# A change to a kernel

A Trainium2 kernel in Tile. Each change is traced through the code before it is run; then its result is given, and at the end why.

## The inputs

From the reference program:

~~~python
D_MODEL = 1024
BATCH = 1
SEQ = 512
DEPTH = 1
HQ_A = 8
HKV_A = 2
DH_A = 64
WINDOW = 128
BLOCK_A = 128
H_B = 4
DK_B = 128
DV_B = 256
GK_RANK = 16
GATE_NORMALIZER = 16.0
CHUNK_B = 64
SUB_B = 16
D_FF = 2816
CONV_W = 3
EPS = 1e-6
QA_W = HQ_A * DH_A
KVA_W = HKV_A * DH_A
QKB_W = H_B * DK_B
VB_W = H_B * DV_B
SPLITS = (QA_W, KVA_W, KVA_W, QKB_W, QKB_W, VB_W, VB_W, GK_RANK, D_MODEL, D_MODEL)
IN_W = QA_W + 2 * KVA_W + 2 * QKB_W + 2 * VB_W + GK_RANK + 2 * D_MODEL
kernel_name = "hybrid_swa_sink_gla_convffn"
_drawn_inputs = setup_inputs
def setup_inputs(seed: int = 0) -> dict:
    key = jax.random.key(seed)
    ks = jax.random.split(key, 17)
    nrm = lambda k, shape, scale: jax.random.normal(k, shape, jnp.float32) * scale
    return {
        "x": nrm(ks[0], (BATCH, SEQ, D_MODEL), 1.0),
        "ln_mix_g": 1.0 + nrm(ks[1], (DEPTH, D_MODEL), 0.05),
        "w_in": nrm(ks[2], (DEPTH, D_MODEL, IN_W), D_MODEL ** -0.5),
        "q_norm_g": 1.0 + nrm(ks[3], (DEPTH, DH_A), 0.05),
        "k_norm_g": 1.0 + nrm(ks[4], (DEPTH, DH_A), 0.05),
        "sinks": nrm(ks[5], (DEPTH, HQ_A), 1.0),
        "w_gk_up": nrm(ks[6], (DEPTH, GK_RANK, QKB_W), GK_RANK ** -0.5),
        "b_gk": nrm(ks[7], (DEPTH, QKB_W), 0.1),
        "gla_norm_g": 1.0 + nrm(ks[8], (DEPTH, DV_B), 0.05),
        "w_branch_a": nrm(ks[9], (DEPTH, QA_W, D_MODEL), QA_W ** -0.5),
        "w_branch_b": nrm(ks[10], (DEPTH, VB_W, D_MODEL), VB_W ** -0.5),
        "w_out": nrm(ks[11], (DEPTH, D_MODEL, D_MODEL), D_MODEL ** -0.5),
        "ln_ffn_g": 1.0 + nrm(ks[12], (DEPTH, D_MODEL), 0.05),
        "w_ffn_in": nrm(ks[13], (DEPTH, D_MODEL, 2 * D_FF), D_MODEL ** -0.5),
        "conv_w": nrm(ks[14], (DEPTH, CONV_W, D_FF), CONV_W ** -0.5),
        "conv_b": nrm(ks[15], (DEPTH, D_FF), 0.02),
        "w_ffn_out": nrm(ks[16], (DEPTH, D_FF, D_MODEL), D_FF ** -0.5),
    }
def setup_inputs(seed=0):
    import zlib
    import numpy as np
    out = dict(_drawn_inputs(seed))
    spreads = {}
    factors = {'q_norm_g': 8.0,
     'k_norm_g': 8.0,
     'sinks': 63.576,
     'b_gk': 3.686,
     'gla_norm_g': 3.405,
     'conv_b': 5.548}
    for name, (base, spread) in spreads.items():
        noise = np.random.default_rng([zlib.crc32(name.encode()), seed]).standard_normal(out[name].shape)
        drawn = base * np.exp(spread * noise) if base else spread * noise
        out[name] = jnp.asarray(drawn.astype(out[name].dtype))
    for name, factor in factors.items():
        out[name] = (out[name] * factor).astype(out[name].dtype)
    return out
~~~

## The kernel

This version passes the check below.

~~~python
from contextlib import ExitStack, contextmanager
import concourse.bass as bass
import concourse.tile as tile
from concourse import mybir
from concourse.masks import make_identity
from concourse._compat import with_exitstack
F32 = mybir.dt.float32
F32R = mybir.dt.float32r
U32 = mybir.dt.uint32
AF = mybir.ActivationFunctionType
ALU = mybir.AluOpType
AX = mybir.AxisListType.X
P = 128
S = 512
D = 1024
NB = S // P
KT = D // P
HQ, HKV, DH = 8, 2, 64
HB, DK, DV = 4, 128, 256
RANK = 16
FF = 2816
NF = FF // P
EPS = 1e-6
O_QA, O_KA, O_QB, O_KB, O_VB, O_RB, O_GK, O_GA, O_GB = 0, 512, 768, 1280, 1792, 2816, 3840, 3856, 4880
STAGES = (32, 8, 2, 1)
NEG = -1.0e30
WARM = 8
@with_exitstack
def hybrid_trunk(ctx: ExitStack, tc: tile.TileContext, x, ln_mix_g, w_in, q_norm_g, k_norm_g, sinks, w_gk_up,
                 b_gk, gla_norm_g, w_branch_a, w_branch_b, w_out, ln_ffn_g, w_ffn_in, conv_w, conv_b, w_ffn_out,
                 out):
    nc = tc.nc
    x, out = x[0], out[0]
    w_in, w_a, w_b, w_o, w_fi, w_fo = (w[0] for w in (w_in, w_branch_a, w_branch_b, w_out, w_ffn_in, w_ffn_out))
    const = ctx.enter_context(tc.tile_pool(name="const", bufs=1))
    wpool = ctx.enter_context(tc.tile_pool(name="wpool", bufs=1))
    apool = ctx.enter_context(tc.tile_pool(name="apool", bufs=1))
    tpool = ctx.enter_context(tc.tile_pool(name="tpool", bufs=1))
    psum = ctx.enter_context(tc.tile_pool(name="psum", bufs=1, space=bass.MemoryType.PSUM))
    uid = [0]
    def nm(s):
        uid[0] += 1
        return f"{s}_{uid[0]}"
    def ctile(shape, name, dt=F32):
        return const.tile(shape, dt, tag=name, name=name)
    def slot(name, dt=F32):
        return apool.tile([P, 2048], dt, tag="slot", name=nm(name), bufs=10)
    def tmp(shape, name, dt=F32):
        n = 1
        for d in shape[1:]:
            n *= d
        tag, size, bufs = ("t0", 16, 12) if n <= 16 else ("t2", 514, 8) if n <= 514 else ("t4", 1040, 3)
        t = tpool.tile([P, size], dt, tag=tag, name=nm(name), bufs=bufs)[0:shape[0], 0:n]
        if len(shape) == 4:
            return t.rearrange("p (a b c) -> p a b c", a=shape[1], b=shape[2])
        return v3(t, shape[1]) if len(shape) == 3 else t
    def bank(name="ps"):
        return psum.tile([P, 512], F32, tag="ps", name=nm(name), bufs=8)
    def v3(ap, a):
        return ap.rearrange("p (a b) -> p a b", a=a)
    def order(ins):
        return tc.keep_in_program_order(ins)
    def matmul(ps, lhsT, rhs, start, stop):
        order(nc.tensor.matmul(ps, lhsT, rhs, start=start, stop=stop))
    def transpose(ps, src, idn):
        order(nc.tensor.transpose(ps, src, idn))
    @contextmanager
    def in_order():
        traced = nc.cur_bb.bb.instructions
        first = len(traced)
        yield
        prev = {}
        for ins in traced[first:]:
            if ins.engine in prev:
                tc.add_manual_dep(ins, prev[ins.engine], mybir.DependencyInfo(
                    mybir.DependencyClass.NoSync, mybir.DependencyReason.DATA), reason="in_order")
            prev[ins.engine] = ins.name
    clock, streams, done, last = [0.0], [], set(), {}
    def step(s):
        try:
            s[0] = clock[0] + next(s[1])
        except StopIteration:
            streams.remove(s)
    def tick(us):
        clock[0] += us
        for s in list(streams):
            if s[0] <= clock[0]:
                step(s)
    def spawn(gen):
        streams.append([clock[0], gen])
        return streams[-1]
    def drain(s):
        while s in streams:
            step(s)
    xs = [slot("x01"), slot("x23")]
    xt = [v3(xs[b // 2], 2)[:, b % 2, :] for b in range(NB)]
    nc.sync.dma_start(xt[0], x[0:P, :])
    mix_rows, mix_row = tmp([KT, P], "mix_rows"), tmp([1, D], "mix_row")
    nc.sync.dma_start(mix_rows, ln_mix_g[0].rearrange("(k p) -> k p", p=P))
    nc.sync.dma_start(mix_row, ln_mix_g)
    ident = ctile([P, P], "ident")
    make_identity(nc, ident)
    neghalf = ctile([P, 16], "neghalf")
    nc.vector.memset(neghalf, -0.5)
    ones = tmp([1, P], "ones")
    nc.vector.memset(ones, 1.0)
    nc.scalar.activation(tmp([P, 16], "table"), neghalf, AF.Square)
    ps = bank("warm")
    for _ in range(WARM):
        matmul(ps[:, 0:P], ident, ident, True, True)
    mix_g = ctile([P, KT], "mix_g")
    r_col, r_row = ctile([P, NB], "r_col"), ctile([P, S], "r_row")
    ps = bank()
    transpose(ps[:, 0:KT], mix_rows[0:KT, 0:P], ident[0:KT, 0:KT])
    nc.vector.tensor_copy(mix_g, ps[:, 0:KT])
    R_CW, R_CB, R_BG, R_GN, R_Q, R_K, NR = 0, 66, 88, 92, 94, 95, 96
    prm = ctile([P, NR], "prm")
    sink = ctile([P, HQ], "sink")
    mask = {}
    def load_params():
        rows = tmp([P, P], "prm_rows")
        nc.sync.dma_start(rows[R_CW:R_CB, :], conv_w[0].rearrange("w (j p) -> (w j) p", p=P))
        nc.sync.dma_start(rows[R_CB:R_BG, :], conv_b[0].rearrange("(j p) -> j p", p=P))
        nc.sync.dma_start(rows[R_BG:R_GN, :], b_gk[0].rearrange("(j p) -> j p", p=P))
        nc.sync.dma_start(rows[R_GN:R_Q, :], gla_norm_g[0].rearrange("(j p) -> j p", p=P))
        for i in range(2):
            nc.sync.dma_start(rows[R_Q:R_K, i * DH:(i + 1) * DH], q_norm_g)
            nc.sync.dma_start(rows[R_K:NR, i * DH:(i + 1) * DH], k_norm_g)
        nc.sync.dma_start(sink, sinks.broadcast_to([P, HQ]))
        return rows
    def params(rows):
        ps = bank()
        transpose(ps[:, 0:NR], rows[0:NR, :], ident[0:NR, 0:NR])
        nc.vector.tensor_copy(prm, ps[:, 0:NR])
        nc.vector.tensor_scalar_mul(prm[:, R_Q:R_K], prm[:, R_Q:R_K], DH ** -0.5)
    def make_masks():
        low = ctile([P, P], "low")
        nc.gpsimd.memset(low, 1.0)
        nc.gpsimd.affine_select(out=low, in_=low, compare_op=ALU.is_ge, fill=0.0, base=0, pattern=[[-1, P]],
                                channel_multiplier=1)
        upp = ctile([P, P], "upp")
        nc.gpsimd.memset(upp, 1.0)
        nc.gpsimd.affine_select(out=upp, in_=upp, compare_op=ALU.is_ge, fill=0.0, base=0, pattern=[[1, P]],
                                channel_multiplier=-1)
        slow = ctile([P, P], "slow")
        nc.gpsimd.memset(slow, 1.0)
        nc.gpsimd.affine_select(out=slow, in_=slow, compare_op=ALU.is_ge, fill=0.0, base=-1, pattern=[[-1, P]],
                                channel_multiplier=1)
        for L in STAGES:
            per = 4 if L > 1 else 2
            ng = P // (per * L)
            m = ctile([P, per - 1, ng], f"smask{L}")
            nc.gpsimd.memset(m, 1.0)
            for j in range(per - 1):
                nc.gpsimd.affine_select(out=m[:, j, :], in_=m[:, j, :], compare_op=ALU.is_ge, fill=0.0, base=-j * L,
                                        pattern=[[-per * L, ng]], channel_multiplier=1)
                nc.gpsimd.affine_select(out=m[:, j, :], in_=m[:, j, :], compare_op=ALU.is_ge, fill=0.0,
                                        base=(j + 1) * L - 1, pattern=[[per * L, ng]], channel_multiplier=-1)
            mask[L] = m
        mask.update(low=low, upp=upp, slow=slow)
    units, chunks = [], []
    def unit(loads, shape):
        units.append((loads, shape, []))
        return len(units) - 1
    def chunk(u, sl, shape, mm):
        chunks.append((u, sl, shape, mm))
    loaded = {}
    def load(u):
        if u in loaded or u >= len(units):
            return
        loads, shape, _ = units[u]
        n = shape[0] * shape[1]
        t = wpool.tile([P, 2048], F32, tag="raw", name=nm("raw"), bufs=3)[:, :n]
        t = t.rearrange("p (a b) -> p a b", a=shape[0])
        for dst, src in loads:
            nc.sync.dma_start(t[:, :, dst[0]:dst[1]], src)
        loaded[u] = t
    split, o1 = {}, []
    def do_split(i):
        if i not in split and i < len(chunks):
            run(split_steps(i))
    def split_steps(i):
        u, sl, shape, _ = chunks[i]
        for uu in range(u, u + 3 if i > 1 else 2):
            load(uu)
        n = shape[0] * shape[1]
        src = loaded[u][:, sl[0], sl[1]]
        if i in o1:
            t = slot("wo1", F32R)
            h, l = t[:, 0:n], t[:, D:D + n]
        else:
            h = wpool.tile([P, 1088], F32R, tag="wh", name=nm("wh"), bufs=4)[:, :n]
            l = wpool.tile([P, 1088], F32R, tag="wl", name=nm("wl"), bufs=4)[:, :n]
        split[i] = h, l = [t.rearrange("p (a b) -> p a b", a=shape[0]) for t in (h, l)]
        half = shape[0] // 2 if i < 2 else shape[0]
        for k in range(0, shape[0], half):
            k = slice(k, k + half)
            nc.scalar.copy(h[:, k], src[:, k])
            nc.vector.tensor_sub(l[:, k], src[:, k], h[:, k].bitcast(F32))
            yield
    def mm3(ps, lh, ll, rh, rl, first, last):
        matmul(ps, lh, rh, first, False)
        matmul(ps, lh, rl, False, False)
        matmul(ps, ll, rh, False, last)
    def rstd(ss, n, scale, name, r=None):
        t = tmp([P, n], name + "_v")
        nc.vector.tensor_scalar(t, ss, scale, EPS, ALU.mult, ALU.add)
        r = tmp([P, n], name + "_r") if r is None else r
        nc.gpsimd.tensor_tensor(r, t, neghalf[:, 0:n], ALU.pow)
        return r
    def act_pair(tag):
        h = apool.tile([P, KT, S], F32R, tag=tag + "h", name=nm(tag + "h"), bufs=1)
        l = apool.tile([P, KT, S], F32R, tag=tag + "l", name=nm(tag + "l"), bufs=1)
        return h, l
    def norm(src, gain, out):
        ss = tmp([P, 1], "nss")
        nc.scalar.activation(out, src, AF.Square, accum_out=ss)
        r = rstd(ss, 1, 1.0 / D, "n")
        nc.vector.scalar_tensor_tensor(out, src, r, gain, ALU.mult, ALU.mult)
    def mix_steps(b):
        tok = slice(b * P, (b + 1) * P)
        H, L = (t[:, :, tok] for t in hT)
        pss = []
        for half in range(2):
            w = slice(half * 512, (half + 1) * 512)
            if b > 0:
                nc.vector.tensor_tensor(xg[b % 2][:, w], xt[b][:, w], mix_g_rows[half], ALU.mult)
                yield
            pss.append(bank())
            for i in range(4):
                c = slice((4 * half + i) * P, (4 * half + i + 1) * P)
                transpose(pss[half][:, i * P:(i + 1) * P], (xg[b % 2] if b else xt[b])[:, c], ident)
            yield
        for half in range(2):
            if b > 0:
                ks = slice(4 * half, 4 * half + 4)
                nc.scalar.copy(H[:, ks, :], v3(pss[half], 4))
                nc.vector.tensor_sub(L[:, ks, :], v3(pss[half], 4), H[:, ks, :].bitcast(F32))
            else:
                for i in range(4):
                    k = 4 * half + i
                    ps, g = pss[half][:, i * P:(i + 1) * P], mix_g[:, k:k + 1]
                    nc.scalar.mul(H[:, k, :], ps, g)
                    nc.vector.scalar_tensor_tensor(L[:, k, :], ps, g, H[:, k, :].bitcast(F32), ALU.mult, ALU.subtract)
            yield
    def mix_norm(b):
        ss = tmp([P, 1], "nss")
        nc.scalar.activation(tmp([P, D], "t4a"), xt[b], AF.Square, accum_out=ss)
        rstd(ss, 1, 1.0 / D, "n", r_col[:, b:b + 1])
    def transpose_steps(h, H, L, b):
        pss = [bank() for _ in range(2)]
        dst = [(slice(None), slice(4 * half, 4 * half + 4), slice(b * P, (b + 1) * P)) for half in range(2)]
        for half, ps in enumerate(pss):
            for i in range(4):
                k = 4 * half + i
                transpose(ps[:, i * P:(i + 1) * P], h[:, k * P:(k + 1) * P], ident)
        yield
        for d, ps in zip(dst, pss):
            nc.scalar.copy(H[d], v3(ps, 4))
            yield
        for d, ps in zip(dst, pss):
            nc.vector.tensor_sub(L[d], v3(ps, 4), H[d].bitcast(F32))
            yield
    def run(steps):
        for _ in steps:
            pass
    hT = act_pair("act")
    st = {}
    def tok_major(act, key, ncols, kts, first, last, evac):
        def mm(i):
            H, L = act()
            if first:
                st[key] = [bank() for _ in range(NB)]
            wh, wl = split[i]
            for j, k in enumerate(kts):
                for b in range(NB):
                    sl = (slice(None), k, slice(b * P, (b + 1) * P))
                    f, l_ = first and j == 0, last and j == len(kts) - 1
                    ps = st[key][b][:, 0:ncols]
                    mm3(ps, H[sl], L[sl], wh[:, j, :], wl[:, j, :], f, l_)
                    if l_:
                        evac(b, ps)
                    tick(3 * ncols / 2400)
            if last:
                done.add(key)
        return mm
    def col_major(act, kt, evac, ncol=1, toks=None):
        def mm(i):
            H, L = act()
            wh, wl = split[i]
            for c in range(ncol):
                ps = bank()
                for t0, t1 in toks or ((0, S),):
                    for k in range(kt):
                        w = slice(c * P, (c + 1) * P)
                        mm3(ps[:, t0:t1], wh[:, k, w], wl[:, k, w], H[:, k, t0:t1], L[:, k, t0:t1], k == 0,
                            k == kt - 1)
                        if k == kt - 1 and t1 == S:
                            evac(c, ps)
                        tick(3 * (t1 - t0) / 2400)
        return mm
    def win(c0, c1, k0=0, k1=KT, w=w_in):
        return w.rearrange("(k p) c -> p k c", p=P)[:, k0:k1, c0:c1]
    act_h = lambda: hT
    zk = slot("zk")[:, 0:NB * 272].rearrange("p (a b) -> p a b", a=NB)
    for u2 in range(2):
        u = unit([((0, 256), win(O_KA, O_QB, 4 * u2, 4 * u2 + 4)),
                  ((256, 272), win(O_GK, O_GA, 4 * u2, 4 * u2 + 4))], (4, 272))
        chunk(u, (slice(0, 4), slice(0, 272)), (4, 272), None)
    def kvg(b, half):
        ps = st["kvg", b] if half else bank()[:, 0:272]
        st["kvg", b] = ps
        wh, wl = split[half]
        for k in range(4):
            sl = (slice(None), 4 * half + k, slice(b * P, (b + 1) * P))
            mm3(ps, hT[0][sl], hT[1][sl], wh[:, k, :], wl[:, k, :], half + k == 0, half + k == 4)
        if half:
            nc.vector.tensor_scalar_mul(zk[:, b, :], ps, r_col[:, b:b + 1])
    def tok_group(act, key, w, c0, evac):
        for u2 in range(2):
            u = unit([((0, 512), win(c0, c0 + 512, 4 * u2, 4 * u2 + 4, w))], (4, 512))
            for c in range(2):
                k0 = 4 * u2 + 2 * c
                chunk(u, (slice(2 * c, 2 * c + 2), slice(0, 512)), (2, 512),
                      tok_major(act, key, 512, (k0, k0 + 1), k0 == 0, k0 == 6, evac))
    def col_group(act, w, c0, ntile, evac):
        for j in range(0, ntile, 2):
            u = unit([((0, 256), win(c0 + j * P, c0 + (j + 2) * P, 0, KT, w))], (KT, 256))
            for c in range(2):
                chunk(u, (slice(0, KT), slice(c * P, (c + 1) * P)), (KT, P),
                      col_major(act, KT, lambda _, ps, j=j + c: evac(j, ps)))
    zqs = []
    def zq(b):
        if not zqs:
            zqs.append(v3(slot("zq"), NB))
        return zqs[0][:, b, :]
    tok_group(act_h, "qa", w_in, O_QA, lambda b, ps: nc.scalar.mul(zq(b), ps, r_col[:, b:b + 1]))
    qk = []
    def qk_evac(which):
        def f(j, ps):
            if not qk:
                qk.extend(v3(slot("qk"), 2 * HB) for _ in range(2))
            for pair in range(2):
                o, t = qk[pair][:, HB * which + j, :], slice(256 * pair, 256 * pair + 256)
                if which == 0:
                    nc.vector.scalar_tensor_tensor(o, ps[:, t], DK ** -0.5, r_row[:, t], ALU.mult, ALU.mult)
                else:
                    nc.vector.tensor_tensor(o, ps[:, t], r_row[:, t], ALU.mult)
        return f
    col_group(act_h, w_in, O_QB, HB, qk_evac(0))
    col_group(act_h, w_in, O_KB, HB, qk_evac(1))
    vb_s = []
    def vb(b):
        if not vb_s:
            vb_s.extend((slot("vb01"), slot("vb23")))
        return v3(vb_s[b // 2], 2)[:, b % 2, :]
    for half in range(2):
        tok_group(act_h, f"vb{half}", w_in, O_VB + 512 * half,
                  lambda b, ps, half=half: nc.scalar.mul(vb(b)[:, half * 512:(half + 1) * 512], ps, r_col[:, b:b + 1]))
    gates = {}
    def gate(which, j):
        key = (which, j // 4)
        if key not in gates:
            gates[key] = v3(slot(f"gate{which}"), 4)
        return gates[key][:, j % 4, :]
    def gate_evac(which):
        def f(j, ps):
            nc.vector.tensor_tensor(gate(which, j), ps, r_row, ALU.mult)
        return f
    col_group(act_h, w_in, O_GA, KT, gate_evac("a"))
    yaT, ybT, mT, h2T = [], [], [], []
    n_a = len(chunks)
    for j in range(0, KT, 4):
        u = unit([((0, 512), win(j * P, (j + 4) * P, 0, 4, w_a))], (4, 512))
        for c in range(2):
            def evac_a(c2, ps, j=j + 2 * c):
                g = gate("a", j + c2)
                nc.vector.tensor_tensor(g, ps, g, ALU.mult)
            chunk(u, (slice(0, 4), slice(c * 256, (c + 1) * 256)), (4, 256), col_major(lambda: yaT, 4, evac_a, 2))
    col_group(act_h, w_in, O_GB, KT, gate_evac("b"))
    n_rb0 = len(chunks)
    def rb_evac(half):
        def f(b, ps):
            y = vb(b)[:, half * 512:(half + 1) * 512]
            s = tmp([P, 512], "t2a")
            r = r_col[:, b:b + 1]
            nc.scalar.activation(s, ps, AF.Sigmoid, scale=r)
            nc.vector.scalar_tensor_tensor(s, ps, r, s, ALU.mult, ALU.mult)
            nc.vector.tensor_tensor(y, y, s, ALU.mult)
        return f
    for half in range(2):
        tok_group(act_h, f"rb{half}", w_in, O_RB + 512 * half, rb_evac(half))
    n_rb = len(chunks)
    class Halves:
        def __init__(self, pair):
            self.pair = pair
        def __getitem__(self, sl):
            p, k, t = sl
            return self.pair[k // 4][p, k % 4, t]
    def evac_b(j, ps):
        if not mT:
            for n in ("mh", "ml"):
                mT.append([v3(slot(n, F32R), 4) for _ in range(2)])
        H, L = (m[j // 4][:, j % 4, :] for m in mT)
        g = gate("b", j)
        nc.vector.tensor_tensor(g, ps, g, ALU.mult)
        nc.vector.tensor_tensor(g, g, gate("a", j), ALU.add)
        nc.scalar.copy(H, g)
        nc.vector.tensor_sub(L, g, H.bitcast(F32))
    def branch_first(i):
        if i < n_rb + 3:
            return
        pss = [bank() for _ in range(4)]
        for half in range(2):
            if half:
                drain(busy["yb"])
            H, L = ybT[half]
            for c, ps in enumerate(pss):
                wh, wl = split[n_rb + c]
                for k in range(4):
                    kk = 4 * half + k
                    mm3(ps, wh[:, kk, :], wl[:, kk, :], H[:, k, :], L[:, k, :], kk == 0, kk == KT - 1)
                    tick(3 * S / 2400)
                if half:
                    evac_b(c, ps)
    act_y = lambda: (Halves([ybT[0][0], ybT[1][0]]), Halves([ybT[0][1], ybT[1][1]]))
    for j in range(0, KT, 2):
        u = unit([((0, 256), win(j * P, (j + 2) * P, 0, KT, w_b))], (KT, 256))
        for c in range(2):
            chunk(u, (slice(0, KT), slice(c * P, (c + 1) * P)), (KT, P), branch_first if j < 4 else
                  col_major(act_y, KT, lambda _, ps, j=j + c: evac_b(j, ps)))
    x1s = []
    def x1(b):
        return v3(x1s[b // 2], 2)[:, b % 2, :]
    act_m = lambda: (Halves(mT[0]), Halves(mT[1]))
    def out_evac(b, ps):
        y = x1(b)[:, 0:512]
        nc.vector.tensor_tensor(y, ps, y, ALU.add)
    tok_group(act_m, "o0", w_o, 0, out_evac)
    n_o0 = len(chunks)
    for u2 in range(2):
        u = unit([((0, 512), win(512, 1024, 4 * u2, 4 * u2 + 4, w_o))], (4, 512))
        for c in range(2):
            o1.append(len(chunks))
            def mm_o1(i, end=len(o1) == 4):
                if not end:
                    return
                H, L = act_m()
                for b in range(NB):
                    ps = bank()
                    for k in range(KT):
                        wh, wl = (t[:, k % 2, :] for t in split[o1[k // 2]])
                        sl = (slice(None), k, slice(b * P, (b + 1) * P))
                        mm3(ps, H[sl], L[sl], wh, wl, k == 0, k == KT - 1)
                        if b and k == 5:
                            run(transpose_steps(h, h2T[0], h2T[1], b - 1))
                    y = x1(b)[:, 512:1024]
                    nc.vector.tensor_tensor(y, ps, y, ALU.add)
                    h = tmp([P, D], "h2")
                    norm(x1(b), st["g2"], h)
                    do_split(i + 1 + b)
                st["h2"] = h
            chunk(u, (slice(2 * c, 2 * c + 2), slice(0, 512)), (2, 512), mm_o1)
    n_o = len(chunks)
    gT_s = []
    def gT(j):
        while len(gT_s) <= j // 4:
            gT_s.append(v3(slot("gT"), 4))
        return gT_s[j // 4][:, j % 4, :]
    conv = {}
    def evac_fa(j, ps):
        a = tmp([P, S + 2], "conva")
        nc.gpsimd.memset(a[:, 0:2], 0.0)
        nc.scalar.copy(a[:, 2:S + 2], ps)
        t = tmp([P, S], "t2a")
        col = lambda w: prm[:, R_CW + w * NF + j:R_CW + w * NF + j + 1]
        nc.scalar.activation(t, ps, AF.Identity, bias=prm[:, R_CB + j:R_CB + j + 1], scale=col(2))
        nc.vector.scalar_tensor_tensor(t, a[:, 1:S + 1], col(1), t, ALU.mult, ALU.add)
        nc.vector.scalar_tensor_tensor(t, a[:, 0:S], col(0), t, ALU.mult, ALU.add)
        nc.scalar.activation(t, t, AF.Silu)
        conv[j] = t
    def evac_fu(j, ps):
        nc.vector.tensor_tensor(gT(j), conv.pop(j), ps, ALU.mult)
    act_h2 = lambda: h2T
    def ffn_first(i):
        if i < n_o + 3:
            return
        pss = [bank() for _ in range(4)]
        for t0, t1 in ((0, 256), (256, S)):
            for c, ps in enumerate(pss):
                wh, wl = split[n_o + c]
                for k in range(KT):
                    mm3(ps[:, t0:t1], wh[:, k, :], wl[:, k, :], h2T[0][:, k, t0:t1], h2T[1][:, k, t0:t1], k == 0,
                        k == KT - 1)
                    if t0 == 0 and c == 2 and k == 0:
                        run(transpose_steps(st["h2"], h2T[0], h2T[1], NB - 1))
                if t0:
                    (evac_fa, evac_fu)[c % 2](c // 2, ps)
    for j in range(0, NF, 2):
        us = [unit([((0, 256), win(o + j * P, o + (j + 2) * P, 0, KT, w_fi))], (KT, 256)) for o in (0, FF)]
        for c in range(2):
            for u, ev in zip(us, (evac_fa, evac_fu)):
                chunk(u, (slice(0, KT), slice(c * P, (c + 1) * P)), (KT, P),
                      ffn_first if j == 0 else
                      col_major(act_h2, KT, lambda _, ps, j=j + c, ev=ev: ev(j, ps)))
    n_fi = len(chunks)
    fo_act = []
    def fo_split(j):
        if j < 2:
            H, L = tmp([P, S], "gh", F32R), tmp([P, S], "gl", F32R)
        else:
            if j == 2:
                fo_act.extend(act_pair("act"))
            H, L = (t[:, j % KT, :] for t in fo_act)
        nc.scalar.copy(H, gT(j))
        nc.vector.tensor_sub(L, gT(j), H.bitcast(F32))
        return H, L
    TAIL = 4
    fo = {}
    def fo_mm(i, j, b, half, wh, wl, H, L):
        ps = st["fo"][b][half]
        t, w = slice(b * P, (b + 1) * P), slice(half * 512, (half + 1) * 512)
        matmul(ps, H[:, t], wh[:, 0, w], start=j == 0, stop=False)
        matmul(ps, H[:, t], wl[:, 0, w], start=False, stop=False)
        matmul(ps, L[:, t], wh[:, 0, w], start=False, stop=j == NF - 1)
    def fo_chunk(j):
        def mm(i):
            if j == 0:
                st["fo"] = [[bank() for _ in range(2)] for _ in range(NB)]
            fo[j] = (i, j) + (split[i], fo_split(j))
            if j < NF - TAIL:
                for b in range(NB):
                    for half in range(2):
                        fo_mm(i, j, b, half, *split[i], *fo[j][3])
            elif j == NF - 1:
                for b in range(NB):
                    for half in range(2):
                        for jj in range(NF - TAIL, NF):
                            ii, _, (wh, wl), (H, L) = fo[jj]
                            fo_mm(ii, jj, b, half, wh, wl, H, L)
                        w = slice(half * 512, (half + 1) * 512)
                        o = tmp([P, 512], "t2a")
                        nc.vector.tensor_tensor(o, st["fo"][b][half], x1(b)[:, w], ALU.add)
                        nc.sync.dma_start(out[b * P:(b + 1) * P, w], o)
        return mm
    for j in range(0, NF, 2):
        u = unit([((0, D), w_fo.rearrange("(k p) c -> p k c", p=P)[:, j:j + 2, :])], (2, D))
        for c in range(2):
            chunk(u, (slice(c, c + 1), slice(0, D)), (1, D), fo_chunk(j + c))
    gla = {}
    def gla_gates():
        params(gla.pop("rows"))
        rb = tmp([P, NB, P], "rb")
        nc.vector.tensor_copy(rb, r_col.unsqueeze(2).broadcast_to([P, NB, P]))
        ps = bank()
        for b in range(NB):
            transpose(ps[:, b * P:(b + 1) * P], rb[:, b, :], ident)
        nc.vector.tensor_copy(r_row, ps)
        Bc = gla["B"] = v3(slot("bc"), HB)
        g3, w3, keep = tmp([P, NB, P], "g3"), tmp([P, S], "w3"), tmp([P, S], "keep")
        nc.gpsimd.memset(w3, 0.0)
        nc.gpsimd.memset(g3, 0.0)
        for i in range(3):
            nc.sync.dma_start(w3[32 * i:32 * i + RANK, :], w_gk_up[0])
            nc.gpsimd.tensor_copy(g3[:, :, 32 * i:32 * i + RANK], zk[:, :, 256:272])
        nc.gpsimd.memset(keep, 1.0)
        nc.gpsimd.memset(v3(keep, NB)[:, :, 0:1], 0.0)
        wst, gst = tmp([P, S], "wst", F32R), tmp([P, S], "gst", F32R)
        nc.scalar.copy(wst, w3)
        nc.vector.tensor_sub(wst[32:64, :], w3[32:64, :], wst[32:64, :].bitcast(F32))
        yield 2
        ps = bank()
        for b in range(NB):
            transpose(ps[:, b * P:(b + 1) * P], g3[:, b, :], ident)
        nc.scalar.copy(gst, ps)
        nc.vector.tensor_sub(gst[64:96, :], ps[64:96, :], gst[64:96, :].bitcast(F32))
        yield 3
        for h in range(HB):
            ps = bank()
            matmul(ps, wst[:, h * DK:(h + 1) * DK], gst, True, True)
            bias = prm[:, R_BG + h:R_BG + h + 1]
            a, m = tmp([P, S], "t2a"), tmp([P, S], "t2b")
            nc.scalar.activation(a, ps, AF.Abs, bias=bias)
            nc.vector.tensor_scalar(m, ps, bias, 0.0, ALU.add, ALU.min)
            nc.scalar.activation(a, a, AF.Exp, scale=-1.0)
            nc.scalar.activation(a, a, AF.Ln, bias=1.0)
            nc.vector.tensor_tensor(m, m, a, ALU.subtract)
            nc.vector.tensor_tensor_scan(Bc[:, h, :], keep, m, 0.0, ALU.mult, ALU.add)
            yield 4
    def gla_stream():
        scr = slot("scr")
        Sst = v3(scr[:, 0:D], HB)
        As = [v3(scr[:, D + 512 * i:D + 512 * (i + 1)], HB) for i in range(2)]
        def parts(n):
            t2 = slice(n % 2 * P, (n % 2 + 1) * P)
            return gla["B"][:, :, n * P:(n + 1) * P], qk[n // 2][:, 0:HB, t2], qk[n // 2][:, HB:2 * HB, t2]
        def stage(n, L):
            Bn, qn, kn = parts(n)
            per = 4 if L > 1 else 2
            group = lambda ap: ap.rearrange("p h (g t) -> p h g t", t=per * L)
            Bg, qg = group(Bn), group(qn)
            Q = [tmp([P, 2, 192], "stQ") for _ in range(2)]
            if L > 1:
                K = tmp([P, HB, P], "stK")
                Bl, Kl = (ap.rearrange("p h (a l) -> p h a l", l=L) for ap in (Bn, K))
                nc.vector.tensor_tensor(Kl, Bl[:, :, :, L - 1:L].broadcast_to([P, HB, P // L, L]), Bl, ALU.subtract)
                nc.scalar.activation(K, K, AF.Exp, scale=1.0 / 16.0)
                nc.gpsimd.tensor_tensor(K, K, kn, ALU.mult)
            else:
                K = kn
            c0 = 0 if L > 1 else P
            for i, q in enumerate(Q):
                hs = slice(2 * i, 2 * i + 2)
                v = q[:, :, c0:192].rearrange("p h (g t) -> p h g t", g=P // (per * L))
                cols = [(j, slice(sum(per - 1 - i for i in range(j)) * L, sum(per - 1 - i for i in range(j + 1)) * L))
                        for j in range(per - 1)]
                for j, c in cols:
                    t = slice((j + 1) * L, per * L)
                    r = Bg[:, hs, :, (j + 1) * L - 1:(j + 1) * L]
                    nc.vector.tensor_tensor(v[:, :, :, c], Bg[:, hs, :, t],
                                            r.broadcast_to([P, 2, P // (per * L), (per - 1 - j) * L]), ALU.subtract)
                nc.scalar.activation(q[:, :, c0:192], q[:, :, c0:192], AF.Exp, scale=1.0 / 16.0)
                for j, c in cols:
                    t = slice((j + 1) * L, per * L)
                    nc.gpsimd.tensor_tensor(v[:, :, :, c], v[:, :, :, c], qg[:, hs, :, t], ALU.mult)
                if L == 1:
                    nc.scalar.copy(q[:, :, 0:P], qn[:, hs, :])
            return K, Q, c0, cols
        seq = [(n, L) for n in range(NB) for L in STAGES]
        ahead = {}
        def prefetch(i):
            if i < len(seq):
                ahead[i] = stage(*seq[i])
        prefetch(0)
        yield 8
        for n in range(NB):
            Bn, qn, kn = parts(n)
            Bl = Bn[:, :, P - 1:P]
            A = As[n % 2]
            nc.gpsimd.memset(A, 0.0)
            kgT = None
            for s, L in enumerate(STAGES):
                i = n * len(STAGES) + s
                prefetch(i + 1)
                K, Q, c0, cols = ahead.pop(i)
                per = 4 if L > 1 else 2
                ng = P // (per * L)
                for x, q in enumerate(Q):
                    ps = bank()[:, 0:384].rearrange("p (h c) -> p h c", h=2)
                    for h in range(2):
                        matmul(ps[:, h, :], K[:, 2 * x + h, :], q[:, h, :], True, True)
                    Ah = A[:, 2 * x:2 * x + 2, :]
                    Ag = Ah.rearrange("p h (g t) -> p h g t", g=ng)
                    pg = ps[:, :, c0:192].rearrange("p h (g t) -> p h g t", g=ng)
                    if L == 1:
                        nc.vector.copy_predicated(Ah, ident.bitcast(U32).unsqueeze(1).broadcast_to([P, 2, P]),
                                                  ps[:, :, 0:P])
                    for j, c in cols:
                        m = mask[L].bitcast(U32)[:, j, :].unsqueeze(1).unsqueeze(3)
                        nc.vector.copy_predicated(Ag[:, :, :, (j + 1) * L:per * L],
                                                  m.broadcast_to([P, 2, ng, (per - 1 - j) * L]), pg[:, :, :, c])
                    if x == 0:
                        yield 1.2
                if s == 0 and n < NB - 1:
                    kg = tmp([P, HB, P], "kg")
                    nc.vector.tensor_tensor(kg, Bl.broadcast_to([P, HB, P]), Bn, ALU.subtract)
                    nc.scalar.activation(kg, kg, AF.Exp, scale=1.0 / 16.0)
                    nc.gpsimd.tensor_tensor(kg, kg, kn, ALU.mult)
                    dec = tmp([P, HB], "dec")
                    nc.scalar.activation(dec, Bl.rearrange("p h o -> p (h o)"), AF.Exp, scale=1.0 / 16.0)
                if s == 2 and n < NB - 1:
                    ps = bank()
                    for h in range(HB):
                        transpose(ps[:, h * P:(h + 1) * P], kg[:, h, :], ident)
                    kgT = tmp([P, HB, P], "kgT")
                    nc.scalar.copy(kgT, v3(ps, HB))
                if s == 2 and n > 0:
                    qg = tmp([P, HB, P], "qg")
                    nc.scalar.activation(qg, Bn, AF.Exp, scale=1.0 / 16.0)
                    nc.gpsimd.tensor_tensor(qg, qg, qn, ALU.mult)
                yield 2.4
            while "vb1" not in done:
                yield 0.5
            v = v3(vb(n), HB)
            ss = tmp([P, HB], "yss")
            sq = tmp([P, D], "t4a")
            pso = []
            for h2 in range(2):
                ps = bank()
                for h in range(2 * h2, 2 * h2 + 2):
                    o = ps[:, h % 2 * DV:(h % 2 + 1) * DV]
                    matmul(o, A[:, h, :], v[:, h, :], True, n == 0)
                    if n > 0:
                        matmul(o, qg[:, h, :], Sst[:, h, :], False, True)
                for h in range(2 * h2, 2 * h2 + 2):
                    o = ps[:, h % 2 * DV:(h % 2 + 1) * DV]
                    nc.scalar.activation(sq[:, h * DV:(h + 1) * DV], o, AF.Square, accum_out=ss[:, h:h + 1])
                    pso.append(o)
            if n < NB - 1:
                for h2 in range(2):
                    ps = bank()
                    for h in range(2 * h2, 2 * h2 + 2):
                        matmul(ps[:, h % 2 * DV:(h % 2 + 1) * DV], kgT[:, h, :], v[:, h, :], True, True)
                    for h in range(2 * h2, 2 * h2 + 2):
                        o = ps[:, h % 2 * DV:(h % 2 + 1) * DV]
                        if n == 0:
                            nc.scalar.copy(Sst[:, h, :], o)
                        else:
                            nc.vector.scalar_tensor_tensor(Sst[:, h, :], Sst[:, h, :], dec[:, h:h + 1], o,
                                                           ALU.mult, ALU.add)
            r = rstd(ss, HB, 1.0 / DV, "y")
            for h in range(HB):
                nc.vector.tensor_scalar_mul(v[:, h, :], pso[h], r[:, h:h + 1])
            yield 1
        done.add("gla")
    def yb_transpose(half):
        if half:
            ybT.append([t[:, 0:4, :] for t in act_pair("act")])
        else:
            ybT.append([v3(slot(s, F32R), 4) for s in ("ybh", "ybl")])
        H, L = ybT[half]
        for n in range(NB):
            ps = bank()
            for k in range(4):
                transpose(ps[:, k * P:(k + 1) * P], vb(n)[:, (4 * half + k) * P:(4 * half + k + 1) * P], ident)
            for e in range(2):
                dst = (slice(None), slice(e, 4, 2), slice(n * P, (n + 1) * P))
                src = v3(ps, 4)[:, e:4:2, :]
                g = prm[:, R_GN + e:R_GN + e + 1]
                nc.scalar.mul(H[dst], src, g)
                nc.vector.scalar_tensor_tensor(L[dst], src, g, H[dst].bitcast(F32), ALU.mult, ALU.subtract)
            yield 1.2
    def attn_norm(n):
        sq = tmp([P, 640], "t4a")
        nc.scalar.activation(sq[:, 0:512], zq(n), AF.Square)
        nc.scalar.activation(sq[:, 512:640], zk[:, n, 0:P], AF.Square)
        ss = tmp([P, HQ + HKV], "ass")
        nc.vector.tensor_reduce(ss, sq.rearrange("p (a b) -> p a b", b=DH), AX, ALU.add)
        r = rstd(ss, HQ + HKV, 1.0 / DH, "a")
        qn, kn = tmp([P, HQ, 2, DH], "qn"), tmp([P, HKV, 2, DH], "kn")
        nc.vector.tensor_tensor(qn, v3(zq(n), HQ).unsqueeze(2).broadcast_to([P, HQ, 2, DH]),
                                r[:, 0:HQ].unsqueeze(2).unsqueeze(3).broadcast_to([P, HQ, 2, DH]), ALU.mult)
        nc.vector.tensor_tensor(kn, v3(zk[:, n, 0:P], HKV).unsqueeze(2).broadcast_to([P, HKV, 2, DH]),
                                r[:, HQ:].unsqueeze(2).unsqueeze(3).broadcast_to([P, HKV, 2, DH]), ALU.mult)
        return qn, kn
    def attn_stream():
        kdT = slot("kdT", F32R).rearrange("p (k i t) -> p k i t", k=HKV, i=2)
        lowm = mask["low"].bitcast(U32).unsqueeze(1).broadcast_to([P, 2, P])
        twice = lambda t, c: t[:, c, :, :].rearrange("p i d -> p (i d)")
        nxt = attn_norm(0)
        yield 8
        for n in range(NB):
            qn, kn = nxt
            qaT = []
            for x in range(2):
                ps = bank()
                for c in range(4):
                    transpose(ps[:, c * P:(c + 1) * P], twice(qn, 4 * x + c), ident)
                q = tmp([P, 4, P], "qaT", F32R)
                nc.scalar.mul(q, v3(ps, 4), prm[:, R_Q:R_K])
                lo = slice(DH, P)
                nc.vector.scalar_tensor_tensor(q[lo], v3(ps[lo], 4), prm[lo, R_Q:R_K], q[lo].bitcast(F32), ALU.mult,
                                               ALU.subtract)
                qaT.append(q)
            ps = bank()
            for c in range(HKV):
                transpose(ps[:, c * P:(c + 1) * P], twice(kn, c), ident)
            h, l = (kdT[:, :, i, n * P:(n + 1) * P] for i in range(2))
            nc.scalar.mul(h, v3(ps[:, 0:256], HKV), prm[:, R_K:NR])
            nc.vector.scalar_tensor_tensor(l, v3(ps[:, 0:256], HKV), prm[:, R_K:NR], h.bitcast(F32), ALU.mult,
                                           ALU.subtract)
            cb = tmp([P, HQ, P + 2], "cb")
            if n == 0:
                nc.gpsimd.memset(cb[:, :, 0:P], NEG)
            nc.gpsimd.tensor_copy(cb[:, :, P:P + 1], sink.unsqueeze(2))
            yield 2.5
            k0 = max(0, n - 1)
            nk = (n + 1 - k0) * P
            for c in range(4):
                ps = v3(bank(), 2)
                for i in range(2):
                    h = 2 * c + i
                    for part in range(2):
                        matmul(ps[:, i, 0:nk], qaT[h // 4][:, h % 4, :], kdT[:, h // 4, part, k0 * P:(n + 1) * P],
                               part == 0, part == 1)
                dst = cb[:, 2 * c:2 * c + 2, 0:P]
                if n > 0:
                    nc.scalar.copy(dst, ps[:, :, 0:P])
                nc.vector.copy_predicated(dst, lowm, ps[:, :, nk - P:nk])
                if c % 2:
                    yield 0.6
            cbv = cb[:, :, 0:P + 1]
            m = tmp([P, HQ], "am")
            nc.vector.tensor_reduce(m, cbv, AX, ALU.max)
            nc.vector.tensor_tensor(cbv, cbv, m.unsqueeze(2).broadcast_to([P, HQ, P + 1]), ALU.subtract)
            nc.scalar.activation(cbv, cbv, AF.Exp)
            s = tmp([P, HQ], "as")
            nc.vector.tensor_reduce(s, cbv, AX, ALU.add)
            rs = tmp([P, HQ], "ars")
            nc.vector.reciprocal(rs, s)
            Pn = cb[:, :, 0:P]
            nc.vector.tensor_tensor(Pn, Pn, rs.unsqueeze(2).broadcast_to([P, HQ, P]), ALU.mult)
            if n < NB - 1:
                nxt = attn_norm(n + 1)
            yield 11
            Po, Pp = tmp([P, HQ, P], "Po"), n and tmp([P, HQ, P], "Pp")
            for g in range(2):
                ps = bank()
                for i in range(4):
                    transpose(ps[:, i * P:(i + 1) * P], Pn[:, 4 * g + i, :], ident)
                hs = slice(4 * g, 4 * g + 4)
                nc.vector.tensor_tensor(Po[:, hs, :], v3(ps, 4), mask["upp"].unsqueeze(1).broadcast_to([P, 4, P]),
                                        ALU.mult)
                if n > 0:
                    nc.vector.tensor_tensor(Pp[:, hs, :], v3(ps, 4),
                                            mask["slow"].unsqueeze(1).broadcast_to([P, 4, P]), ALU.mult)
                yield 1.6
            va = lambda b, k: zk[:, b, P + k * DH:P + (k + 1) * DH]
            yield 2
            for k in range(HKV):
                ps = bank()
                for i in range(2):
                    o = ps[i * DH:(i + 1) * DH, 0:256]
                    hs = slice(4 * k + i, 4 * k + 4, 2)
                    matmul(o, va(n, k), Po[:, hs, :], True, n == 0)
                    if n > 0:
                        matmul(o, va(n - 1, k), Pp[:, hs, :], False, True)
                nc.scalar.copy(v3(zq(n), 4)[:, 2 * k:2 * k + 2, :], v3(ps[:, 0:256], 2))
            yield 0.5
        yaT.extend(v3(slot(s, F32R), 4) for s in ("yah", "yal"))
        H, L = yaT
        for k in range(4):
            src = zqs[0].rearrange("p b (k t) -> p k b t", k=4)[:, k, :, :]
            nc.scalar.copy(v3(H[:, k, :], NB), src)
            nc.vector.tensor_sub(v3(L[:, k, :], NB), src, v3(H[:, k, :], NB).bitcast(F32))
            yield 1
        done.add("attn")
    def gate_sigmoids(which):
        for key in ((which, 0), (which, 1)):
            for j in range(4):
                g = gates[key][:, j, :]
                nc.scalar.activation(g, g, AF.Sigmoid)
                yield 2
    load(0)
    nc.sync.dma_start(xt[1], x[P:2 * P, :])
    load(1)
    for b in range(2, NB):
        nc.sync.dma_start(xt[b], x[b * P:(b + 1) * P, :])
    t = [mix_steps(b) for b in range(NB)]
    w = [split_steps(i) for i in range(2)]
    def go(*steps):
        for g in steps:
            next(g)
    xg = slot("xg")
    xg = [xg[:, 0:D], xg[:, D:2 * D]]
    mix_g_rows = []
    with in_order():
        go(t[0], t[0])
        for half in range(2):
            mix_g_rows.append(bank())
            matmul(mix_g_rows[half], ones, mix_row[:, half * 512:(half + 1) * 512], True, True)
        go(t[0], w[0], w[0], t[0])
        kvg(0, 0)
        mix_norm(0)
        go(t[1], t[1], t[1], t[1], t[1], t[1], w[1], w[1])
        kvg(1, 0)
        go(t[2], t[2], t[2], t[2])
        kvg(0, 1)
        mix_norm(1)
        go(t[2], t[2])
        kvg(1, 1)
        mix_norm(2)
        go(t[3], t[3], t[3], t[3], t[3], t[3])
        kvg(2, 0)
        kvg(2, 1)
        mix_norm(3)
        do_split(2)
        kvg(3, 0)
        kvg(3, 1)
        do_split(3)
        make_masks()
    busy = {}
    for i in range(len(chunks)):
        if i < 2:
            continue
        for k in range(3):
            do_split(i + k)
        if i == 2:
            gla["rows"] = load_params()
            busy["gates"] = spawn(gla_gates())
        if i == n_o0 - 4:
            x1s.extend((slot("x1a"), slot("x1b")))
            for b in range(NB):
                nc.sync.dma_start(x1(b), x[b * P:(b + 1) * P, :])
            st["g2"] = tmp([P, D], "g2")
            nc.sync.dma_start(st["g2"], ln_ffn_g.broadcast_to([P, D]))
        if i == n_o0:
            h2T.extend(act_pair("act"))
        if i == n_a:
            busy["siga"] = spawn(gate_sigmoids("a"))
            drain(busy["attn"])
            if "gla" not in busy:
                busy["gla"] = spawn(gla_stream())
        if i == n_rb0:
            busy["sigb"] = spawn(gate_sigmoids("b"))
        if i == n_rb0 + 3:
            drain(busy["gla"])
        if i == n_rb - 4:
            busy["yb"] = spawn(yb_transpose(0))
        if i == n_rb:
            drain(busy["yb"])
            busy["yb"] = spawn(yb_transpose(1))
        chunks[i][3](i)
        if "qa" in done and "attn" not in busy:
            busy["attn"] = spawn(attn_stream())
        if "vb0" in done and "gla" not in busy and busy["attn"] not in streams:
            drain(busy["gates"])
            busy["gla"] = spawn(gla_stream())
_INS = ["x", "ln_mix_g", "w_in", "q_norm_g", "k_norm_g", "sinks", "w_gk_up", "b_gk", "gla_norm_g", "w_branch_a",
        "w_branch_b", "w_out", "ln_ffn_g", "w_ffn_in", "conv_w", "conv_b", "w_ffn_out"]
_OUTS = [((1, 512, 1024), "float32")]
def kernel(**inputs):
    import numpy as _np
    import concourse.bacc as _bacc
    import concourse.tile as _tile
    from concourse import mybir as _mybir
    from concourse.bass_utils import run_bass_kernel_spmd as _run
    nc = _bacc.Bacc("TRN2", target_bir_lowering=False, num_devices=1)
    arrays, args = {}, []
    for name in _INS:
        a = _np.ascontiguousarray(inputs[name])
        arrays[f"in_{name}_dram"] = a
        args.append(nc.dram_tensor(f"in_{name}_dram", a.shape, _mybir.dt.from_np(a.dtype), kind="ExternalInput").ap())
    for i, (shape, dtype) in enumerate(_OUTS):
        dt = _mybir.dt.from_np(_np.dtype(dtype))
        args.append(nc.dram_tensor(f"out_{i}_dram", shape, dt, kind="ExternalOutput").ap())
    with _tile.TileContext(nc) as tc:
        hybrid_trunk(tc, *args)
    r = _run(nc, [arrays], core_ids=[0])
    return r.results[0]["out_0_dram"]
~~~

## The check

Each version is built for the chip and then run in the instruction-level simulator with its race detector on. The run must end, and the outputs must be finite and agree with the reference within bounds. A version can fail by a data race, a semaphore race, a deadlock, NaN or inf, wrong values, a read of memory that it has not written, or a refusal by the build. The simulator fills memory that was never written with NaN and refuses most reads of bytes that still belong to an earlier tile. Tile gives a tile its slot at its first write; tiles of one tag take their slots in the order in which the code first writes them, while other ready work may be reordered; a deadlock over slots is found when the kernel is built.

## Change 1, to the kernel above

~~~diff
--- before.py
+++ after.py
@@ -24,7 +24,6 @@
 O_QA, O_KA, O_QB, O_KB, O_VB, O_RB, O_GK, O_GA, O_GB = 0, 512, 768, 1280, 1792, 2816, 3840, 3856, 4880
 STAGES = (32, 8, 2, 1)
 NEG = -1.0e30
-WARM = 8
 @with_exitstack
 def hybrid_trunk(ctx: ExitStack, tc: tile.TileContext, x, ln_mix_g, w_in, q_norm_g, k_norm_g, sinks, w_gk_up,
                  b_gk, gla_norm_g, w_branch_a, w_branch_b, w_out, ln_ffn_g, w_ffn_in, conv_w, conv_b, w_ffn_out,
@@ -105,9 +104,11 @@
     ones = tmp([1, P], "ones")
     nc.vector.memset(ones, 1.0)
     nc.scalar.activation(tmp([P, 16], "table"), neghalf, AF.Square)
-    ps = bank("warm")
-    for _ in range(WARM):
-        matmul(ps[:, 0:P], ident, ident, True, True)
+    warm = bank("warm")
+    def fill(n):
+        for _ in range(n):
+            matmul(warm[:, 0:P], ident, ident, True, True)
+    fill(6)
     mix_g = ctile([P, KT], "mix_g")
     r_col, r_row = ctile([P, NB], "r_col"), ctile([P, S], "r_row")
     ps = bank()
@@ -237,10 +238,11 @@
                 nc.scalar.copy(H[:, ks, :], v3(pss[half], 4))
                 nc.vector.tensor_sub(L[:, ks, :], v3(pss[half], 4), H[:, ks, :].bitcast(F32))
             else:
-                for i in range(4):
-                    k = 4 * half + i
-                    ps, g = pss[half][:, i * P:(i + 1) * P], mix_g[:, k:k + 1]
+                ks = [(k, pss[half][:, k % 4 * P:(k % 4 + 1) * P], mix_g[:, k:k + 1])
+                      for k in range(4 * half, 4 * half + 4)]
+                for k, ps, g in ks:
                     nc.scalar.mul(H[:, k, :], ps, g)
+                for k, ps, g in ks:
                     nc.vector.scalar_tensor_tensor(L[:, k, :], ps, g, H[:, k, :].bitcast(F32), ALU.mult, ALU.subtract)
             yield
     def mix_norm(b):
@@ -314,8 +316,8 @@
         for k in range(4):
             sl = (slice(None), 4 * half + k, slice(b * P, (b + 1) * P))
             mm3(ps, hT[0][sl], hT[1][sl], wh[:, k, :], wl[:, k, :], half + k == 0, half + k == 4)
-        if half:
-            nc.vector.tensor_scalar_mul(zk[:, b, :], ps, r_col[:, b:b + 1])
+    def kvg_out(b):
+        nc.vector.tensor_scalar_mul(zk[:, b, :], st["kvg", b], r_col[:, b:b + 1])
     def tok_group(act, key, w, c0, evac):
         for u2 in range(2):
             u = unit([((0, 512), win(c0, c0 + 512, 4 * u2, 4 * u2 + 4, w))], (4, 512))
@@ -859,25 +861,32 @@
         for half in range(2):
             mix_g_rows.append(bank())
             matmul(mix_g_rows[half], ones, mix_row[:, half * 512:(half + 1) * 512], True, True)
-        go(t[0], w[0], w[0], t[0])
+        go(t[0], w[0], w[0], t[1])
+        fill(2)
         kvg(0, 0)
+        go(t[1], t[1], t[1], t[0], w[1], w[1])
+        fill(2)
+        go(t[1], t[1])
         mix_norm(0)
-        go(t[1], t[1], t[1], t[1], t[1], t[1], w[1], w[1])
         kvg(1, 0)
         go(t[2], t[2], t[2], t[2])
         kvg(0, 1)
+        go(t[2], t[2])
         mix_norm(1)
-        go(t[2], t[2])
+        kvg_out(0)
         kvg(1, 1)
-        mix_norm(2)
         go(t[3], t[3], t[3], t[3], t[3], t[3])
+        kvg_out(1)
         kvg(2, 0)
         kvg(2, 1)
-        mix_norm(3)
+        mix_norm(2)
         do_split(2)
+        kvg_out(2)
         kvg(3, 0)
         kvg(3, 1)
+        mix_norm(3)
         do_split(3)
+        kvg_out(3)
         make_masks()
     busy = {}
     for i in range(len(chunks)):
~~~

### Trace

1. The hunks in order.
   - `WARM` is deleted. The warm-up becomes `warm = bank("warm")` with `fill(n)`, called as `fill(6)`, then twice as `fill(2)` inside `in_order()`. It touches one PSUM bank of tag `ps` and `ident`.
   - In `mix_steps`, the b == 0 evacuation issues four `nc.scalar.mul` first, then four `scalar_tensor_tensor`. It touches two `pss` banks and `hT`.
   - `kvg` loses its final scale. `kvg_out(b)` reads `st["kvg", b]` and `r_col` and writes `zk`.
   - The start-up schedule is reordered: the `t[0]`, `t[1]`, `w[1]` steps, the `mix_norm` calls and the `kvg_out` calls.

2. Names. Does anything still read `WARM` or the old `ps` of the warm-up? The only user of `WARM` was the replaced loop, and the next lines do `ps = bank()` again before the `mix_rows` transpose. `fill` closes over `warm`, which nothing rebinds. No loose name.

3. The b == 0 evacuation. For half 1, k runs 4..7; `k % 4 * P:(k % 4 + 1) * P` gives columns 0..127 up to 384..511, and `mix_g[:, k:k + 1]` uses columns 4..7. The old code used `4 * half + i` with column i, which is the same mapping. Each L[k] reads H[k] written by the mul in the first loop. ScalarE and VectorE both read one PSUM bank; the Trainium skill's PSUM page says that even two reads collide in one bank and quadrant, so they must be separated. Both go through the same tile, and Tile serializes cross-engine accesses to one bank within a tensor. Closed.

4. Generator step counts. `mix_steps(0)` yields four times: transposes 0, transposes 1, evacuation 0, evacuation 1. For b > 0 there are six: xg half 0, transposes 0, xg half 1, transposes 1, evacuation 0, evacuation 1. In the new schedule t[0] gets 2 + 1 + 1 = 4. t[1] gets 1, then 3, then 2, total 6. t[2] gets 4 + 2, t[3] gets 6. w[0] gets 2 and w[1] gets 2, matching `half = shape[0] // 2` with shape[0] = 4. No generator is exhausted, so no StopIteration, and none is left short.

5. Does each `kvg` read only written activations?
   - `kvg(0, 0)` needs H, L for k 0..3 of block 0: t[0]'s third step wrote them. It needs `split[0]`: both w[0] steps precede. Evacuation 1 of t[0] is not yet issued, but k 4..7 are not read.
   - `kvg(1, 0)` follows t[1]'s fifth and sixth steps.
   - `kvg(0, 1)` needs k 4..7 of block 0, written at t[0]'s fourth step in the third `go`, and `split[1]`, completed by `w[1], w[1]` in that same `go`.
   - `kvg(1, 1)` needs only t[1] and split[1]. `kvg(2, *)` follows t[2]'s last two steps; `kvg(3, *)` follows t[3]'s six.

   Every read has its writer earlier.

6. `kvg_out`. Is `r_col[:, b]` written first? `mix_norm(0)` precedes `kvg(1, 0)`, well before `kvg_out(0)`; `mix_norm(1)` precedes `kvg_out(1)`; `mix_norm(2)` precedes `do_split(2)` and `kvg_out(2)`; `mix_norm(3)` precedes `kvg_out(3)`. Is the accumulation complete? `half + k == 4` is last only at half 1, k 3, and the calls `kvg(0,1)`, `kvg(1,1)`, `kvg(2,1)`, `kvg(3,1)` precede their outs. The operand is one PSUM tensor with a [P, 1] SBUF scalar and an SBUF output, the same legal form as before. All four blocks of `zk` are filled before `gla_gates` and `attn_norm` read them.

7. `has_written`. The kvg(0) group stays open while other groups start. The skill's PSUM page says a `first_mm` clears the bits of a whole bank in its quadrants. Can `fill(2)` or t[1]'s transposes clear it? They write their own tiles, and two live tiles never share a bank. The kvg bank's last reader is `kvg_out(0)`, so it stays live. Closed.

8. PSUM slots under `in_order()`, where each engine is chained in traced order. Does a bank's first write wait on a release that comes later on PE?
   - Order: warm, mix_g bank, t0a, t0b, rows0, rows1, kvg0, t1a, t1b, kvg1, t2a, t2b, t3a, t3b, kvg2, kvg3.
   - At t1a: warm, t0b, rows0, rows1, kvg0, t1a are live; the mix_g bank and t0a have earlier readers. That is 6.
   - At t1b, the ninth tile: 7 live. warm is still pending, since its last `fill(2)` comes later.
   - At kvg1: rows0, rows1, kvg0, kvg1, 4 live. At t2b: 6. At t3b: at most 5, plus kvg2 afterwards.

   The peak is 7 of 8.

9. Would a strict rotation matter, giving tile nine warm's slot? That would be a cycle, as `fill` follows t1b on PE. Tile allocates from a free pool of slots. The existing tag `slot` agrees: x1a and x1b are followed by four wo1 and six gT tiles over ten slots while x1 is read at the very end, which a rotation could not serve. The mix_g bank or t0a serves t1b, so no cycle.

10. Cross-engine cycles. t[1]'s first step on VectorE now precedes `kvg(0, 0)`; it waits on the `mix_g_rows` matmuls, earlier on PE, and on the xt[1] DMA, issued before the block. The second `fill(2)` waits on nothing new. `kvg_out(b)` waits on the GpSimd pow, which waits on VectorE's `tensor_scalar` and ScalarE's Square, all traced earlier. Every edge points backwards in trace order.

11. Other pools. xg halves: t[1] writes xg[1], t[2] writes xg[0], t[3] rewrites xg[1] after t[1]'s transposes; Tile tracks it. `mix_norm` takes a t4 tile (3 slots) and t0 tiles (12), whose accessors all lie inside the call. `zk` now first writes at `kvg_out(0)`, still before `zq`; xg, x01, x23 and zk take 4 of 10. `do_split(2)` loads units 2, 3, 4 into 3 raw slots; units 0 and 1 were split earlier.

12. Weighing. No fault was found. The riskiest new access is t1b's first transpose while `warm` is held by a later `fill(2)`; it closes on the count of 7 live banks of `bufs=8`. The arithmetic and each accumulation order are unchanged, so a pass is expected.

Verdict before the run: it passes the check (chance of passing: 95 in 100).

### Result

The version passed the check.

## Why change 1 passed

A near version read memory that it had not written, or went out of bounds:

~~~text
RuntimeError: Attempt to read data for sbuf tensor r_col_96 (id: 15) accessed memory that's uninitialized
~~~

From that version to this one:

~~~diff
--- before.py
+++ after.py
@@ -317,6 +317,6 @@
             sl = (slice(None), 4 * half + k, slice(b * P, (b + 1) * P))
             mm3(ps, hT[0][sl], hT[1][sl], wh[:, k, :], wl[:, k, :], half + k == 0, half + k == 4)
-        if half:
-            nc.vector.tensor_scalar_mul(zk[:, b, :], ps, r_col[:, b:b + 1])
+    def kvg_out(b):
+        nc.vector.tensor_scalar_mul(zk[:, b, :], st["kvg", b], r_col[:, b:b + 1])
     def tok_group(act, key, w, c0, evac):
         for u2 in range(2):
@@ -874,14 +874,18 @@
         go(t[2], t[2])
         mix_norm(1)
+        kvg_out(0)
         kvg(1, 1)
         go(t[3], t[3], t[3], t[3], t[3], t[3])
+        kvg_out(1)
         kvg(2, 0)
         kvg(2, 1)
         mix_norm(2)
         do_split(2)
+        kvg_out(2)
         kvg(3, 0)
         kvg(3, 1)
         mix_norm(3)
         do_split(3)
+        kvg_out(3)
         make_masks()
     busy = {}
~~~

The fragile place is the scale of `zk` by `r_col[:, b:b + 1]`. That column is written only inside `mix_norm(b)`, by the Pool `pow` in `rstd`, and this change moves the `mix_norm` calls later.

In the near version `kvg(b, 1)` did the scaling itself. Blocks 0 and 1 were safe: `mix_norm(0)` comes before `kvg(0, 1)`, and `mix_norm(1)` comes before `kvg(1, 1)`. But `kvg(2, 1)` stood before `mix_norm(2)`, and `kvg(3, 1)` before `mix_norm(3)`. The multiply for block 2 was therefore traced before any writer of column 2. Tile orders accesses by the traced order, so it had no write for that read to wait on. The message names `r_col_96` as uninitialized. It gives no column, so column 2 is likely, being first in trace order.

Here `kvg` ends at the matmuls and leaves its result in `st["kvg", b]`. The calls `kvg_out(2)` and `kvg_out(3)` follow `mix_norm(2)` and `mix_norm(3)`. The deciding rule, that a VectorE read of a tile needs an earlier traced write, comes from the code's order and the message.

The later read keeps the PSUM bank live longer. The count still peaks at 7 of `bufs=8`, when the second bank of `t[1]` is written and `warm` still awaits its last `fill(2)`.

The trace in hindsight. Step 6 decided it: it placed each `mix_norm(b)` before `kvg_out(b)` for all four blocks, which is exactly the order the near version broke for blocks 2 and 3. Steps 4 and 5 hold on recount: 4 generator steps for `t[0]`, 6 each for `t[1]` to `t[3]`, and every matmul input written earlier. Step 8's peak of 7 banks also recounts. The pass settles that the build finds no slot cycle around `warm`, the doubt of steps 8 and 9. It settles nothing about the chip. No step rested on left-out lines.

To carry over. When a schedule change moves the producer of a per-block scalar later, check for every block, not only the first, that the traced write comes before the evacuation that reads it. If the evacuation is split off to follow it, recount the PSUM banks it keeps live.
